# An eleventh staging slot and a new slot rotation for the adaLN modulation weights, and earlier issue of the first loads on the sync queue

A Trainium2 kernel in raw Bass, reviewed for correctness before it was run.

## The reference

~~~python
import math
import jax, jax.numpy as jnp
from jax import lax
import numpy as np
D_MODEL = 2048
BATCH = 1
SEQ = 256
DEPTH = 1
GRID_W = 64
CTX_LEN = 256
MIX_W = D_MODEL
GDN_W = MIX_W // 2
HYENA_W = MIX_W - GDN_W
GDN_HEADS = 8
GDN_HEAD_DIM = GDN_W // GDN_HEADS
GDN_CONV = 5
GDN_CHUNK = 64
HYENA_CONV = 3
HYENA_EMB = 33
HYENA_FILTER_W = 64
HYENA_DECAY_TARGET = 1e-2
HYENA_FAST_PCT = 0.3
HYENA_SLOW_PCT = 1.5
D_FF = ((8 * D_MODEL // 3 + 255) // 256) * 256
EPS = 1e-6
COL_K = 0
COL_V = COL_K + GDN_W
COL_Q = COL_V + GDN_W
COL_BETA = COL_Q + GDN_W
COL_Z = COL_BETA + 4 * GDN_HEADS
COL_HY = COL_Z + GDN_W
IN_COLS = COL_HY + 3 * HYENA_W
kernel_name = "hybrid_gdn_hyena_prefix_dit_block"
def _rmsnorm(x, g):
    xf = x.astype(jnp.float32)
    y = xf * lax.rsqrt(jnp.mean(xf * xf, axis=-1, keepdims=True) + EPS)
    return (y * g.astype(jnp.float32)).astype(x.dtype)
def _l2norm(x):
    xf = x.astype(jnp.float32)
    return xf * lax.rsqrt(jnp.sum(xf * xf, axis=-1, keepdims=True) + EPS)
def _dwconv(u, w):
    K = w.shape[0]
    pad = K // 2
    L = u.shape[1]
    up = jnp.pad(u, ((0, 0), (pad, pad), (0, 0)))
    out = up[:, 0:L] * w[0]
    for i in range(1, K):
        out = out + up[:, i:i + L] * w[i]
    return out
def _adaln(cvec, w_mod, b_mod):
    m = jax.nn.silu(cvec) @ w_mod + b_mod
    return jnp.split(m[..., None, :], 6, axis=-1)
def _heads(t):
    return t.reshape(t.shape[:-1] + (GDN_HEADS, GDN_HEAD_DIM))
def _gdn_gates(ba, a_log, dt_bias):
    ba = ba.astype(jnp.float32).reshape(ba.shape[:-1] + (2, 2, GDN_HEADS))
    beta = jax.nn.sigmoid(ba[..., 0, :, :])
    g = -jnp.exp(a_log.astype(jnp.float32)) * jax.nn.softplus(ba[..., 1, :, :] + dt_bias.astype(jnp.float32))
    return beta, g
def _to_chunks(t):
    B, L, H = t.shape[:3]
    t = t.reshape((B, L // GDN_CHUNK, GDN_CHUNK, H) + t.shape[3:])
    return jnp.moveaxis(t, (1, 3), (0, 2))
def _gdn_chunks(k, v, beta, g):
    kc, vc, bc, gc = _to_chunks(k), _to_chunks(v), _to_chunks(beta), _to_chunks(g)
    gcum = jnp.cumsum(gc, axis=-1)
    idx = jnp.arange(GDN_CHUNK)
    strict = idx[:, None] > idx[None, :]
    diff = jnp.where(strict, gcum[..., :, None] - gcum[..., None, :], 0.0)
    kk = jnp.einsum('nbhid,nbhjd->nbhij', kc, kc)
    a_strict = jnp.where(strict, bc[..., :, None] * kk * jnp.exp(diff), 0.0)
    lower_unit = a_strict + jnp.eye(GDN_CHUNK, dtype=a_strict.dtype)
    rhs = jnp.concatenate([vc * bc[..., None], kc * (bc * jnp.exp(gcum))[..., None]], axis=-1)
    sol = lax.linalg.triangular_solve(lower_unit, rhs, left_side=True, lower=True, unit_diagonal=True)
    dv = vc.shape[-1]
    return kc, gcum, sol[..., :dv], sol[..., dv:]
def _gdn_scan(kc, gcum, u, w, s0, emit):
    def step(s, xs):
        k_n, g_n, u_n, w_n = xs
        v_new = u_n - jnp.einsum('bhcd,bhde->bhce', w_n, s)
        g_last = g_n[..., -1]
        s_next = s * jnp.exp(g_last)[..., None, None] + jnp.einsum(
            'bhcd,bhce->bhde', k_n * jnp.exp(g_last[..., None] - g_n)[..., None], v_new)
        return s_next, ((s, v_new) if emit else None)
    return lax.scan(step, s0, (kc, gcum, u, w))
def _gdn_direction(q, k, v, beta, g, s0):
    kc, gcum, u, w = _gdn_chunks(k, v, beta, g)
    s_fin, (s_start, v_new) = _gdn_scan(kc, gcum, u, w, s0, True)
    qc = _to_chunks(q)
    idx = jnp.arange(GDN_CHUNK)
    incl = idx[:, None] >= idx[None, :]
    diff = jnp.where(incl, gcum[..., :, None] - gcum[..., None, :], 0.0)
    attn = jnp.where(incl, jnp.einsum('nbhid,nbhjd->nbhij', qc, kc) * jnp.exp(diff), 0.0)
    o = (jnp.einsum('nbhcd,nbhde->nbhce', qc * jnp.exp(gcum)[..., None], s_start)
         + jnp.einsum('nbhij,nbhje->nbhie', attn, v_new))
    N, B, H, C, E = o.shape
    return jnp.moveaxis(o, (0, 2), (1, 3)).reshape(B, N * C, H, E), s_fin
def _gdn_final_state(k, v, beta, g, s0):
    kc, gcum, u, w = _gdn_chunks(k, v, beta, g)
    s_fin, _ = _gdn_scan(kc, gcum, u, w, s0, False)
    return s_fin
def _hyena_filter(L, w1, b1, f1, w2, b2, f2, w3, b3, f3, w4):
    f32 = jnp.float32
    t = jnp.arange(L, dtype=f32)
    t01 = t / max(L - 1, 1)
    bands = (HYENA_EMB - 1) // 2
    freqs = jnp.linspace(1e-4, bands - 1, bands, dtype=f32)
    ang = (2.0 * math.pi / L) * t[:, None] * freqs[None, :]
    z = jnp.concatenate([t01[:, None], jnp.cos(ang), -jnp.sin(ang)], axis=-1)
    h = jnp.sin(f1.astype(f32) * (z @ w1.astype(f32) + b1.astype(f32)))
    h = jnp.sin(f2.astype(f32) * (h @ w2.astype(f32) + b2.astype(f32)))
    h = jnp.sin(f3.astype(f32) * (h @ w3.astype(f32) + b3.astype(f32)))
    h = h @ w4.astype(f32)
    max_decay = math.log(HYENA_DECAY_TARGET) / HYENA_FAST_PCT
    min_decay = math.log(HYENA_DECAY_TARGET) / HYENA_SLOW_PCT
    deltas = jnp.abs(jnp.linspace(min_decay, max_decay, HYENA_W, dtype=f32))
    window = jnp.exp(-t01[:, None] * deltas[None, :])
    return h * jnp.tile(window, (1, 2))
def _long_conv_bidir(u, filt):
    L, C = u.shape[1], u.shape[2]
    hf, hb = filt[:, :C], filt[:, C:]
    taps = jnp.concatenate([hf, jnp.zeros((1, C), filt.dtype), hb[:0:-1]], axis=0)
    U = jnp.fft.rfft(u.astype(jnp.float32), n=2 * L, axis=1)
    K = jnp.fft.rfft(taps, n=2 * L, axis=0)
    y = jnp.fft.irfft(U * K[None], n=2 * L, axis=1)[:, :L]
    return y.astype(u.dtype)
def _mixer(h, s0_f, s0_b, p):
    B, L, _ = h.shape
    proj = h @ p['w_in']
    qkv = jax.nn.silu(_dwconv(proj[..., COL_K:COL_BETA], p['conv_qkv']))
    k = _l2norm(_heads(qkv[..., COL_K:COL_V]))
    v = _heads(qkv[..., COL_V:COL_Q]).astype(jnp.float32)
    q = _l2norm(_heads(qkv[..., COL_Q:COL_BETA])) * (GDN_HEAD_DIM ** -0.5)
    beta, g = _gdn_gates(proj[..., COL_BETA:COL_Z], p['a_log'], p['dt_bias'])
    o_f, s_f = _gdn_direction(q, k, v, beta[:, :, 0], g[:, :, 0], s0_f)
    o_b, s_b = _gdn_direction(jnp.flip(q, 1), jnp.flip(k, 1), jnp.flip(v, 1),
                              jnp.flip(beta[:, :, 1], 1), jnp.flip(g[:, :, 1], 1), s0_b)
    z = jax.nn.silu(_heads(proj[..., COL_Z:COL_HY]).astype(jnp.float32))
    o = _rmsnorm(o_f + jnp.flip(o_b, 1), p['gdn_norm']) * z
    o = o.reshape(B, L, GDN_W).astype(h.dtype)
    hy = _dwconv(proj[..., COL_HY:], p['conv_hy']) + p['conv_hy_b']
    x0, x1, vh = jnp.split(hy, 3, axis=-1)
    uh = x1 * vh
    filt = _hyena_filter(L, p['filt_w1'], p['filt_b1'], p['filt_freq1'], p['filt_w2'], p['filt_b2'],
                         p['filt_freq2'], p['filt_w3'], p['filt_b3'], p['filt_freq3'], p['filt_w4'])
    y = x0 * (_long_conv_bidir(uh, filt) + p['hyena_bias'] * uh)
    out = jnp.concatenate([o, y], axis=-1) @ p['w_out']
    return out, s_f, s_b
def _block(s, mod, s0_f, s0_b, p):
    sh_a, sc_a, g_a, sh_f, sc_f, g_f = mod
    h = _rmsnorm(s, p['norm_pre_mix']) * (1.0 + sc_a) + sh_a
    out, s_f, s_b = _mixer(h, s0_f, s0_b, p)
    s = s + g_a * _rmsnorm(out, p['norm_post_mix'])
    h = _rmsnorm(s, p['norm_pre_ffn']) * (1.0 + sc_f) + sh_f
    ff = (jax.nn.silu(h @ p['w_gate']) * (h @ p['w_up'])) @ p['w_down']
    s = s + g_f * _rmsnorm(ff, p['norm_post_ffn'])
    return s, s_f, s_b
def _context_states(ctx, mod, p):
    sh_a, sc_a = mod[0], mod[1]
    h = _rmsnorm(ctx, p['norm_pre_mix']) * (1.0 + sc_a) + sh_a
    kv = jax.nn.silu(_dwconv(h @ p['w_in'][:, COL_K:COL_Q], p['conv_qkv'][:, COL_K:COL_Q]))
    k = _l2norm(_heads(kv[..., :GDN_W]))
    v = _heads(kv[..., GDN_W:]).astype(jnp.float32)
    beta, g = _gdn_gates(h @ p['w_in'][:, COL_BETA:COL_Z], p['a_log'], p['dt_bias'])
    s0 = jnp.zeros((ctx.shape[0], GDN_HEADS, GDN_HEAD_DIM, GDN_HEAD_DIM), jnp.float32)
    s_f = _gdn_final_state(k, v, beta[:, :, 0], g[:, :, 0], s0)
    s_b = _gdn_final_state(jnp.flip(k, 1), jnp.flip(v, 1), jnp.flip(beta[:, :, 1], 1), jnp.flip(g[:, :, 1], 1), s0)
    return s_f, s_b
def setup_inputs(seed: int = 0) -> dict:
    key = jax.random.key(seed)
    ks = jax.random.split(key, 34)
    f32 = jnp.float32
    D, NL = D_MODEL, DEPTH
    def nrm(k, shape, scale):
        return jax.random.normal(k, shape, f32) * scale
    dt = jnp.exp(jax.random.uniform(ks[13], (NL, 2, GDN_HEADS), f32, math.log(1e-3), math.log(1e-1)))
    return {
        'x': nrm(ks[0], (BATCH, SEQ, D), 1.0),
        'c': nrm(ks[1], (BATCH, D), 1.0),
        'ctx': nrm(ks[2], (BATCH, CTX_LEN, D), 1.0),
        'c_ctx': nrm(ks[3], (D,), 1.0),
        'w_mod': nrm(ks[4], (NL, D, 6 * D), 0.5 * D ** -0.5),
        'b_mod': nrm(ks[5], (NL, 6 * D), 0.02),
        'norm_pre_mix': 1.0 + nrm(ks[6], (NL, D), 0.05),
        'norm_post_mix': 1.0 + nrm(ks[7], (NL, D), 0.05),
        'norm_pre_ffn': 1.0 + nrm(ks[8], (NL, D), 0.05),
        'norm_post_ffn': 1.0 + nrm(ks[9], (NL, D), 0.05),
        'w_in': nrm(ks[10], (NL, D, IN_COLS), D ** -0.5),
        'conv_qkv': nrm(ks[11], (NL, GDN_CONV, 3 * GDN_W), GDN_CONV ** -0.5),
        'a_log': jnp.log(jax.random.uniform(ks[12], (NL, 2, GDN_HEADS), f32, 1.0, 16.0)),
        'dt_bias': dt + jnp.log(-jnp.expm1(-dt)),
        'gdn_norm': 1.0 + nrm(ks[14], (NL, GDN_HEAD_DIM), 0.05),
        'conv_hy': nrm(ks[15], (NL, HYENA_CONV, 3 * HYENA_W), HYENA_CONV ** -0.5),
        'conv_hy_b': nrm(ks[16], (NL, 3 * HYENA_W), 0.02),
        'filt_w1': nrm(ks[17], (NL, HYENA_EMB, HYENA_FILTER_W), HYENA_EMB ** -0.5),
        'filt_b1': nrm(ks[18], (NL, HYENA_FILTER_W), 0.02),
        'filt_freq1': 1.0 + nrm(ks[19], (NL, HYENA_FILTER_W), 0.05),
        'filt_w2': nrm(ks[20], (NL, HYENA_FILTER_W, HYENA_FILTER_W), HYENA_FILTER_W ** -0.5),
        'filt_b2': nrm(ks[21], (NL, HYENA_FILTER_W), 0.02),
        'filt_freq2': 1.0 + nrm(ks[22], (NL, HYENA_FILTER_W), 0.05),
        'filt_w3': nrm(ks[23], (NL, HYENA_FILTER_W, HYENA_FILTER_W), HYENA_FILTER_W ** -0.5),
        'filt_b3': nrm(ks[24], (NL, HYENA_FILTER_W), 0.02),
        'filt_freq3': 1.0 + nrm(ks[25], (NL, HYENA_FILTER_W), 0.05),
        'filt_w4': nrm(ks[26], (NL, HYENA_FILTER_W, 2 * HYENA_W), 0.02),
        'hyena_bias': nrm(ks[27], (NL, HYENA_W), 1.0),
        'w_out': nrm(ks[28], (NL, MIX_W, D), MIX_W ** -0.5),
        'w_gate': nrm(ks[29], (NL, D, D_FF), D ** -0.5),
        'w_up': nrm(ks[30], (NL, D, D_FF), D ** -0.5),
        'w_down': nrm(ks[31], (NL, D_FF, D), D_FF ** -0.5),
    }
def reference(x, c, ctx, c_ctx, w_mod, b_mod, norm_pre_mix, norm_post_mix, norm_pre_ffn, norm_post_ffn,
              w_in, conv_qkv, a_log, dt_bias, gdn_norm, conv_hy, conv_hy_b,
              filt_w1, filt_b1, filt_freq1, filt_w2, filt_b2, filt_freq2, filt_w3, filt_b3, filt_freq3, filt_w4,
              hyena_bias, w_out, w_gate, w_up, w_down):
    for layer in range(DEPTH):
        p = {
            'norm_pre_mix': norm_pre_mix[layer], 'norm_post_mix': norm_post_mix[layer],
            'norm_pre_ffn': norm_pre_ffn[layer], 'norm_post_ffn': norm_post_ffn[layer],
            'w_in': w_in[layer], 'conv_qkv': conv_qkv[layer], 'a_log': a_log[layer], 'dt_bias': dt_bias[layer],
            'gdn_norm': gdn_norm[layer], 'conv_hy': conv_hy[layer], 'conv_hy_b': conv_hy_b[layer],
            'filt_w1': filt_w1[layer], 'filt_b1': filt_b1[layer], 'filt_freq1': filt_freq1[layer],
            'filt_w2': filt_w2[layer], 'filt_b2': filt_b2[layer], 'filt_freq2': filt_freq2[layer],
            'filt_w3': filt_w3[layer], 'filt_b3': filt_b3[layer], 'filt_freq3': filt_freq3[layer],
            'filt_w4': filt_w4[layer], 'hyena_bias': hyena_bias[layer], 'w_out': w_out[layer],
            'w_gate': w_gate[layer], 'w_up': w_up[layer], 'w_down': w_down[layer],
        }
        mod_x = _adaln(c, w_mod[layer], b_mod[layer])
        mod_c = _adaln(c_ctx[None], w_mod[layer], b_mod[layer])
        if layer + 1 < DEPTH:
            s0 = jnp.zeros((ctx.shape[0], GDN_HEADS, GDN_HEAD_DIM, GDN_HEAD_DIM), jnp.float32)
            ctx, s_f, s_b = _block(ctx, mod_c, s0, s0, p)
        else:
            s_f, s_b = _context_states(ctx, mod_c, p)
        x, _, _ = _block(x, mod_x, s_f, s_b, p)
    return x
_drawn_inputs = setup_inputs
def setup_inputs(seed=0):
    import zlib
    import numpy as np
    out = dict(_drawn_inputs(seed))
    spreads = {}
    factors = {'ctx': 4.404,
     'c_ctx': 7.879,
     'norm_post_mix': 3.475,
     'norm_pre_ffn': 2.855,
     'norm_post_ffn': 3.787,
     'gdn_norm': 8.0,
     'conv_hy_b': 5.956,
     'filt_b1': 8.0,
     'filt_freq1': 8.0,
     'filt_b2': 8.0,
     'filt_freq2': 8.0,
     'filt_b3': 8.0,
     'filt_freq3': 8.0}
    for name, (base, spread) in spreads.items():
        noise = np.random.default_rng([zlib.crc32(name.encode()), seed]).standard_normal(out[name].shape)
        drawn = base * np.exp(spread * noise) if base else spread * noise
        out[name] = __import__('jax').numpy.asarray(drawn.astype(out[name].dtype))
    for name, factor in factors.items():
        out[name] = (out[name] * factor).astype(out[name].dtype)
    return out
~~~

## The kernel before

This version passed the check below.

Parts that the change does not touch are left out, as marked.

~~~python
from contextlib import ExitStack
import numpy as np
import concourse.bass as bass
from concourse import mybir
F32 = mybir.dt.float32
F32R = mybir.dt.float32r
BF16 = mybir.dt.bfloat16
I32 = mybir.dt.int32
ALU = mybir.AluOpType
ACT = mybir.ActivationFunctionType
P = 128
D = 2048
KT_N = D // P
SEQ = 256
TOK = 512
CH = 128
NCHUNK = TOK // CH
HEADS = 8
HD = 128
HY_CH = 1024
FF = 5632
FF_T = FF // P
EPS = 1e-6
KW, HW_ = 5, 3
EMB = 33
FW = 64
PI_IN = float(np.nextafter(np.float32(np.pi), np.float32(0)))
TWO_PI = (6.28125, float(np.float32(round((2 * np.pi - 6.28125) * 2 ** 20) / 2 ** 20)))
TWO_PI += (2 * np.pi - sum(TWO_PI),)
TILE = 2048
ORDER = ((2, 3, 0, 1), (3, 2, 1, 0))
LEVELS = (1, 2, 4, 8, 16, 32, 64)
RAW_SLOTS, SPLIT_SLOTS = 3, 2
# ... lines 34 to 40 left out
class Stream:
# ... lines 42 to 55 left out
    def free(self, slots, p, i, j):
        if isinstance(i, int):
            g = self.gap(slots, self.tile(p, i, j))
        else:
            g = min(self.gap(slots, self.tile(p, n, j)) for n in range(p.iters))
        return None if g is None else self.tile(p, i, j) - g + 1
# ... lines 62 to 69 left out
    def refill(self, p, i, j):
        if isinstance(i, int):
            t = self.tile(p, i, j)
            return [self.at(u) for u in range(t + 1, min(t + 4, self.total)) if self.release[u] == t]
        found = None
        for n in range(p.iters if p.joined else p.iters - 1):
            t = self.tile(p, n, j)
# ... lines 77 to 90 left out
def host_constants():
    f = np.float32
    i, j = np.arange(P)[:, None], np.arange(P)[None, :]
    c = {}
    m = levels_mask()
    pairs = m | m.transpose(0, 2, 1)
    blocks = np.stack([np.where((i // s) % 2 == 0, i >= j, i <= j) for s in LEVELS[1:]])
    masks = np.concatenate([pairs, blocks]).transpose(1, 0, 2).astype(f)
    halves = (masks.view(np.uint32) >> 16).astype(np.uint16)
    c["c_lev"] = np.ascontiguousarray(halves).view(np.float32)
    squares = np.stack([i == j, i <= j, i >= j, np.ones((P, P), bool)]).transpose(1, 0, 2).astype(f).reshape(P, 4 * P)
    t = np.arange(SEQ, dtype=np.float64)[:, None]
    w = 2 * np.pi * (np.arange(SEQ, dtype=np.float64)[None, :] + 0.5) / (2 * SEQ)
    C, S = np.cos(t * w), np.sin(t * w)
    tile = lambda a: a.astype(f).reshape(2, P, SEQ).transpose(1, 0, 2)
    c["c_dft"] = np.stack([tile(C), tile(S), tile(C.T / SEQ), tile(-S.T / SEQ)], axis=1).copy()
    t32 = np.arange(SEQ, dtype=f)
    t01 = (t32 / f(SEQ - 1)).astype(f)
    bands = (EMB - 1) // 2
    freqs = np.linspace(1e-4, bands - 1, bands, dtype=f)
    ang = (f(2.0 * np.pi / SEQ) * t32[:, None] * freqs[None, :]).astype(f)
    z = np.concatenate([t01[:, None], np.cos(ang), -np.sin(ang)], axis=-1).astype(f)
    c["c_pos"] = z.T.copy()
    hi, lo = np.log(1e-2) / 0.3, np.log(1e-2) / 1.5
    deltas = np.abs(np.linspace(lo, hi, HY_CH, dtype=f))
    c["c_sq"] = np.concatenate([squares, (-t01).reshape(2, P).T], axis=1).astype(f).copy()
    c["c_rates"] = deltas.reshape(1, HY_CH).copy()
    return c
def build(nc, A, out):
    ctx = ExitStack()
    with ctx:
        base0 = (nc.sbuf_base + 63) // 64 * 64
        KB = 1024
        def at(name, kb, shape, dt=F32):
            return nc.alloc_sbuf_tensor_at(name, shape, dt, offset=base0 + int(kb * KB))
        def sem(name):
            return ctx.enter_context(nc.semaphore(name))
        hh = at("h_hi", 0, [P, KT_N, TOK], F32R)
        hl = at("h_lo", 32, [P, KT_N, TOK], F32R)
        raw = [at(f"w_raw{s}", 64 + 8 * s, [P, TILE]) for s in range(RAW_SLOTS)]
        whi = [at(f"w_hi{s}", 88 + 8 * s, [P, TILE], F32R) for s in range(SPLIT_SLOTS)]
        wlo = [at(f"w_lo{s}", 104 + 8 * s, [P, TILE], F32R) for s in range(SPLIT_SLOTS)]
        whi += [at("w_hi_extra", 156, [P, TILE], F32R), at("w_hi_front", 188, [P, TILE], F32R)]
        wlo += [at("w_lo_extra", 132, [P, TILE], F32R), at("w_lo_front", 80, [P, TILE], F32R)]
        lev = at("lev", 120, [P, 13, P], BF16)
        sqt = at("squares", 124, [P, 4 * P + 2])
        sq = sqt[:, 0:4 * P].rearrange("p (s n) -> p s n", s=4)
        tabs = at("tabs", 126, [P, 7, NCHUNK, 2 * HEADS])
        gt = at("g_tok", 123.25, [P, NCHUNK, 2 * HEADS])
        vec = at("vectors", 127.75, [P, 4, KT_N])
        modc = at("mod", 128, [P, 2, 96])
        bmod = at("bmod", 128.75, [P, 96])
        taps = at("taps", 129.125, [P, HEADS, 15])
        hytaps = at("hytaps", 129.625, [P, HEADS, 9])
        hybias = at("hy_biases", 129.90625, [P, HEADS, 3])
        small = at("small", 130, [P, 64])
        cvec = at("c_vec", 130.5, [P, 3, 2 * KT_N])
        hv = [at(f"head_vectors{u}", kb, [P, 7 * NCHUNK * 2]) for u, kb in enumerate((131, 205.0625))]
        gst = at("g_static", 131.25, [P, 2, 2, NCHUNK])
        gtr = at("g_tok_hi_lo", 123.5, [P, 2, NCHUNK, 2 * HEADS], F32R)
        ss = at("sumsq", 131.375, [P, 4, 6])
        ct = at("head_taps", 131.5, [P, 15])
        hct = at("hy_taps", 131.625, [P, 12])
        mct = at("middle_taps", 131.5625, [P, 3])
        hmct = at("hy_middle_taps", 131.6875, [P, 6])
        scal = at("scales", 131.75, [P, 2, 2, KT_N])
        mixf = at("mix_f32", 132, [P, HEADS, SEQ])
        x0 = at("hy_x0", 140, [P, HEADS, SEQ])
        silu = [at("k_silu", 140, [P, 2, SEQ]), at("v_silu", 142, [P, 2, SEQ]), at("q_silu", 144, [P, 1, SEQ])]
        th = at("conv_tanh", 145, [P, 2, SEQ])
        zbuf = at("z_raw", 147, [P, SEQ])
        utok = at("u_tok", 148, [P, 2, HY_CH])
        pre = at("pre_conv", 156, [P, 2, SEQ + 4])
        cx1 = at("hy_x1", 158.0625, [P, SEQ])
        cvh = at("hy_v", 159.0625, [P, SEQ])
        zs = at("z_silu", 160.0625, [P, SEQ])
        G0_ = 161.0625
        qT = at("q_T", G0_, [P, 2, P])
        bA, bM, bY, bDT, bD, bBeta = (at(n, G0_ + 1 + 2 * q, [P, NCHUNK, P])
                                      for q, n in enumerate(("A", "M", "YT", "DT", "D", "beta_rows")))
        ex = at("decay_kq", G0_ + 13, [P, 2, P])
        ktok, vtok, kT, qe = ([at(f"{n}{u}", G0_ + 14 + 8 * u + 2 * q, [P, NCHUNK, P]) for u in range(2)]
                              for q, n in enumerate(("k_tok", "v_tok", "k_T", "qe")))
        bZ = [at(f"Z{d}", G0_ + 30 + 2 * d, [P, NCHUNK, P]) for d in range(2)]
        att, bS, vt = ([at(f"{n}{d}", G0_ + 34 + 2 * q + d, [P, 2, P]) for d in range(2)] for q, n in enumerate(("attn", "S", "v_new")))
        vs = [at(f"v_scaled{d}", G0_ + 40 + 0.5 * d, [P, P]) for d in range(2)]
        oraw = at("o_raw", G0_ + 41, [P, 2, P])
        strict = at("strict_squares", 204.0625, [P, 2, P])
        trir = at("triangles", 205.75, [P, 2, P], F32R)
        bMr, bYr, bDTr, bDr = (at(n, G0_ + 1 + 2 * q, [P, NCHUNK, P], F32R)
                               for q, n in ((1, "g_f_hi"), (2, "g_b_lo"), (3, "g_f_lo"), (4, "g_b_hi")))
        rqe = at("q_scales", 205.3125, [P, 4])
        ssb = at("sumsq_o", 205.375, [P, 4, 2])
        xc = at("xc", 156, [P, KT_N, TOK])
        xsq = [at(f"x_sq{u}", kb, [P, 4, TOK]) for u, kb in enumerate((188, 148))]
        rr = at("rms", 192, [P, 3, TOK])
        rows = at("mod_rows", 198, [P, TOK])
        cpad = at("c_padded", 201.0625, [P, KT_N, 32])
        sel = at("row_select", 203.0625, [P, 2])
        gw = at("w_gates", 120, [P, KT_N, 2, 16])
        gw_raw = at("w_gates_raw", 96, [P, KT_N, 4, 32])
        gsel = at("gate_select", 200, [P, 2, 2, 16])
        mraw = [at(f"w_mod_raw{s}", kb, [P, TILE]) for s, kb in enumerate((88, 104, 96, 112, 64, 72, 140, 188, 24, 148))]
        mraw_h = [at(f"w_mod_raw_h{j}", kb, [P, TILE]) for j, kb in enumerate((164, 172, 180, 148))]
        MOD_SLOT = [0, 1, 2, 3, 4, 5, 6, 0, 1, 2, 3, 4, 5, 9, 6, 0, 4, 5, 6, 4, 3, 2, 8, 6, 4, 3, 2, 8, 6, 5, 3, 2]
        macc_h = at("w_mod_sum_h", 80, [P, 512])
        mpiece_h = [at(f"w_mod_piece_h{s}", 82 + 2 * s, [P, 512]) for s in range(3)]
        macc_o = at("w_mod_sum_o", 148, [P, 4, 512])
        mtile_o = [at(f"w_mod_tile_o{s}", 188 + 8 * s, [P, TILE]) for s in range(2)]
        macc_d = at("w_mod_sum_d", 22, [P, 512])
        mpiece_d = [at(f"w_mod_piece_d{s}", 24 + 2 * s, [P, 512]) for s in range(4)]
        gb = at("gate_rows", 158.0625, [P, 2, TOK])
        filt = at("filt", 8, [P, 2, 2 * HY_CH])
        dft_f = at("dft_front", 24, [P, 2, 2, SEQ])
        fm = at("filter_mlp", 28, [P, 4, SEQ])
        hb0 = at("hy_bias", 36, [1, HY_CH])
        fw = at("filter_w", 40, [P, 3 * FW + 2 * HY_CH])
        ab = at("taps_sum_diff", 48, [P, 2, 2, HY_CH])
        kri_f = [at(f"k_re_im_front{part}", kb, [P, 2, 4, SEQ]) for part, kb in enumerate((132, 148))]
        win = at("window", 80, [P, 2, HY_CH])
        wrates = at("window_rates", 32, [1, HY_CH])
        fv = at("filter_v", 207.0625, [FW, 8])
        kri = at("k_re_im", 32, [P, KT_N, TOK])[:, :, SEQ:]
        dft = at("dft", 80, [P, 4, 2, SEQ])
        pp = [[at(f"prod{part}{f}", kb, [P, HY_CH]) for f, kb in enumerate(kbs)]
              for part, kbs in enumerate(((162.0625, 166.0625), (170.0625, 179.0625)))]
        hyt = at("hy_products", 175.0625, [P, 2, 2, SEQ])
        mh = at("mix_hi", 0, [P, KT_N, SEQ], F32R)
        ml = at("mix_lo", 16, [P, KT_N, SEQ], F32R)
        xres = at("x_res", 32, [P, KT_N, SEQ])
        ot = at("proj_out", 48, [P, KT_N, SEQ])
        r2 = at("rms2", 164, [P, 3, SEQ])
        osq = at("o_sq", 167, [P, 2, SEQ])
        xsq2 = at("x_res_sq", 140, [P, 8, SEQ])
        h2f = at("h2_unshifted", 170, [P, KT_N, SEQ])
        h2 = at("h2_hi_lo", 0, [P, KT_N, 2, SEQ], F32R)
        h2h, h2l = h2[:, :, 0], h2[:, :, 1]
        fhi = at("ff_hi", 131.75, [P, FF_T, SEQ], F32R)
        flo = (at("ff_lo_a", 48, [P, 12, SEQ], F32R), at("ff_lo_b", 175.75, [P, 32, SEQ], F32R))
        fs = at("ff_silu", 60, [P, 2, SEQ])
        fa = at("ff_act", 62, [P, 2, SEQ])
        gs = at("ff_gate", 120, [P, 2, SEQ])
        uh = at("ff_up", 122, [P, 2, SEQ])
        scal2 = at("scales2", 131, [P, 3, KT_N])
        dn = at("down_out", 0, [P, 2, D])
        dsq = at("down_sq", 16, [P, 2, 512])
        r3 = at("rms3", 21, [P, 4, 2])
        dss = at("down_sumsq", 21.0625, [P, 4, 2])
        rdiag = at("rms_diagonal", 20, [P, 2, P])
        res = at("result", 48, [P, KT_N, SEQ])
        G = [ctx.enter_context(nc.psum_tensor(f"g{i}", [P, 512], F32)) for i in range(6)]
        O = [ctx.enter_context(nc.psum_tensor(f"o{i}", [P, 512], F32)) for i in range(2)]
        H0, Hf = Phase("head0", 3, 1, [2, 1, 0], [0, 3, 0]), Phase("heads_first", 6, 1, [1, 0] * 3, [1, 0] * 3)
        H = Phase("heads", 12, 3, [1, 0] * 6, [1, 0] * 6, joined=True)
        HT = Phase("heads_tail", 11, 1, [1, 0] * 5 + [1], [1, 0] * 5 + [1])
        W0, W = Phase("out0", 2, 1), Phase("out", 14, 1)
        Fa0 = Phase("ffa0", 4, 1, [2, 0, 1, 2], [0, 2, 1, 0])
        Fa, Fb = Phase("ffa", 4, 5, RAW_OF_4, [1, 0] * 2), Phase("ffb", 4, 16, RAW_OF_4, [1, 0] * 2)
        DN_TILES = FF_T // 4
        DN = Phase("down", 44, 1, split=[1, 0] * 22, loads=[2 if q in (2, 5, 8) else 1 for q in range(DN_TILES)] * 4)
        st = Stream([H0, Hf, H, HT, W0, W, Fa0, Fa, Fb, DN])
        st.plan()
        N_CONST, N_HEAD_CONST = 2, 6
        in_order = lambda a, p, first: (A[a], [first + j for j in range(p.n)], p.n)
        of_heads = lambda h: [7 * (h + 1) + j for j in range(3)] + [7 * h + j for j in range(3, 6)]
        src = {"head0": in_order("w_heads_t", H0, 0),
               "heads_first": (A["w_heads_t"], of_heads(0), 0), "heads": (A["w_heads_t"], of_heads(1) + of_heads(2), 14),
               "heads_tail": (A["w_heads_t"], [7 * HEADS - 4, 7 * HEADS - 3, 7 * HEADS - 2] + [7 * h + 6 for h in range(HEADS)], 0),
               "out0": in_order("w_out_t", W0, 0), "out": in_order("w_out_t", W, 2),
               "ffa0": in_order("w_ff_t", Fa0, 0), "ffa": in_order("w_ff_t", Fa, 4),
               "ffb": in_order("w_ff_t", Fb, 24)}
        DNK = 11
        kri_d = nc.dram_tensor("k_re_im_spilled", (P, KT_N, SEQ), F32, kind="Internal").ap()
        landed = [sem(f"raw_landed{s}") for s in range(RAW_SLOTS)]
        hi_ready, lo_ready, w_used = sem("w_hi_ready"), sem("w_lo_ready"), sem("w_tile_used")
        head_consts_in = sem("head_consts_in")
        c_in, consts_in, res_in, stored = sem("c_in"), sem("consts_in"), sem("res_in"), sem("stored")
        x_in = [sem(f"x_in{j}") for j in range(4)]
        cs_ready, cs_act, xsq_done, xsum_done, xn_done = sem("c_ready"), sem("c_act"), sem("x_squared"), sem("x_summed"), sem("x_normed")
        xsq_used, xsum_rows = sem("x_sq_used"), sem("x_sum_rows")
        mod_landed = [sem(f"mod_landed{s}") for s in range(len(mraw))]
        lev_in, rates_in, rates_pe, win_ready = sem("lev_in"), sem("window_rates_in"), sem("window_rates_spread"), sem("window_ready")
        mod_used, rows_out, rows_t, mod_cols = sem("mod_tile_used"), sem("mod_rows_out"), sem("mod_rows_t"), sem("mod_cols")
        mpiece_landed, mtile_landed, dpiece_landed = ([sem(f"mod_{n}_landed{s}") for s in range(c)]
                                                      for n, c in (("head", 3), ("out", 2), ("down", 4)))
        first_landed, first_used = [sem(f"mod_first_landed{j}") for j in range(4)], sem("mod_first_used")
        mtile_done, macc_used = sem("mod_late_piece_done"), sem("mod_sum_used")
        scal_ready, hx_ready, h_hi, h_lo = sem("scales_ready"), sem("h_ctx_scaled"), sem("h_hi_ready"), sem("h_lo_ready")
        gates_act, gates_dve, gates_t = sem("gates_act"), sem("gates_dve"), sem("gates_pe")
        gw_in, gw_packed, gparts, gparts_out, gsum = sem("gate_weights_in"), sem("gate_weights_packed"), sem("gate_parts"), sem("gate_parts_out"), sem("gates_summed")
        evac, taps_done, tanh_st, silu_done = sem("head_tile_out"), sem("conv_taps_done"), sem("conv_tanh"), sem("silu_done")
        z_tanh, zs_done, uh_t, uh_out = sem("z_tanh"), sem("z_silu_done"), sem("uh_transposed"), sem("uh_out")
        inv_pe, inv_act, inv_dve = sem("inverse_pe"), sem("inverse_act"), sem("inverse_dve")
        beta_rows, att_done = sem("beta_rows"), sem("attention_done")
        scan_pe, scan_act, scan_dve = ([sem(f"scan_{n}_{m}") for m in "fb"] for n in ("pe", "act", "dve"))
        o_pe, o_act, o_dve = sem("o_pe"), sem("o_act"), sem("o_dve")
        filt_in, filt_in2, fl_pe, fl_act, fl_dve = (sem("filter_mlp_in"), sem("filter_in"), sem("filter_pe"), sem("filter_act"),
                                                    sem("filter_dve"))
        filt_zero = sem("filter_first_back_tap_zero")
        filt_pad, filt_in_w = sem("filter_rows_padded"), sem("filter_inner_weights_in")
        kri_out, kri_in, dft_in = sem("k_re_im_stored"), sem("k_re_im_back"), sem("dft_back")
        hy_u, hy_p, hy_b, hy_y = sem("hyena_transformed"), sem("hyena_products"), sem("hyena_back"), sem("hyena_out")
        y_hi, y_lo, mix_hi, mix_lo = sem("hyena_hi"), sem("hyena_lo"), sem("mix_hi_ready"), sem("mix_lo_ready")
        wo_free, wo_sq, wo_sum, post1 = sem("out_bank_free"), sem("out_sq"), sem("out_sq_used"), sem("res_done")
        r_ln, r_exp, r_done, h2_s = sem("rms2_log_ready"), sem("rms2_first_ready"), sem("rms2_ready"), sem("h2_scaled")
# ... lines 296 to 300 left out
        LV = range(1, 7)
        STEPS = {"ip": ["tok", "dec", "dT", "kT", "qT", "kk", "u"] + [x for l in LV for x in (f"DN{l}", f"Y{l}", f"UT{l}") if x != "DN1"],
# ... lines 303 to 331 left out
        HEAD_TILES, TAIL_TILES = "kvqzxh", "zxh" + "y" * HEADS
        FIRST_OUT = (0, 1, 2, 3, 4, 5, 6, 8, 9, 10, 11, 12, 13, 14, 15, 7)
        def tile_number(p, i, j):
            return st.tile(p, i, j)
        PAIR_USES, HEAD_PIECES = (11, 11, 10), 16 * (HEADS - 1)
# ... lines 337 to 352 left out
        IDN, TRI, ONES = sq[:, 0], (sq[:, 1], sq[:, 2]), sq[:, 3]
        hvv = [t[:].rearrange("p (t c d) -> p t c d", t=7, c=NCHUNK) for t in hv]
        BETA, HALF_BETA, EG, NEG_BETA_EG, E_REM, E_LAST, BETA_GAP = range(7)
        X, Y, Z, F, OO = G[0], G[1], G[2], (G[3], G[4]), G[5]
        BOTH = (0, 1)
# ... lines 358 to 380 left out
        def split_lo(e, p, i, j):
            e.wait_ge(hi_ready, st.tile(p, i, j) + 1)
            e.tensor_tensor(wlo[p.split[j]][:], raw[p.raw[j]][:], whi[p.split[j]][:].bitcast(F32),
                            ALU.subtract).then_inc(lo_ready, 1)
        def refill(e, split, p, i, j):
            e.wait_ge(w_used, st.tile(p, i, j) + 1)
            for u in st.refill(p, i, j):
                split(e, *u)
        def tile_done(e, p, i, j):
            e.wait_ge(w_used, st.tile(p, i, j) + 1)
        def upper_ready(e, p, i, j):
            e.wait_ge(hi_ready, st.tile(p, i, j) + 1)
        def lower_ready(e, p, i, j):
            e.wait_ge(lo_ready, st.tile(p, i, j) + 1)
# ... lines 395 to 428 left out
        DN_BANKS = ((O[0], O[1]), (G[2], G[3]))
        TURN_BANKS = (O[0], O[1], G[0], G[1], G[5], G[4], G[2], G[3])
        DN_GROUP = lambda i, j: (j // DN_TILES, j % DN_TILES)
# ... lines 432 to 440 left out
        def inverse_pe(pe, h, u, step):
# ... lines 442 to 451 left out
            elif step == "dec":
                w_ia(pe, h, "vt")
                for n, (d, g) in enumerate(((0, bMr), (0, bDTr), (1, bDr), (1, bYr))):
                    last = pe.matmul(Y[:, :], trir[:, d], g[:].rearrange("p c n -> p (c n)"), start=(n == 0), stop=(n == 3))
            elif step == "dT":
# ... lines 457 to 555 left out
        def filter_mlp_pe(pe, l):
# ... lines 557 to 559 left out
            else:
                pe.wait_ge(filt_in, 16 * 3)
            w, x = (fw[0:FW, l * FW:(l + 1) * FW], fm[0:FW, 0]) if l else (fw[0:EMB, 0:FW], fm[0:EMB, 3])
            pe.matmul(G[3][0:FW, 0:SEQ], w, x, start=True, stop=True).then_inc(fl_pe, 1)
# ... lines 564 to 700 left out
        def _(pe):
            def chunk(m, *between):
                for j in range(4):
                    t = 4 * m + j
                    s = MOD_SLOT[t]
                    pe.wait_ge(mod_landed[s], 16 * MOD_SLOT[:t + 1].count(s))
                    if j == 0 and m >= 2:
                        pe.wait_ge(rows_out, m - 1)
                    if t == 28:
                        pe.wait_ge(fl_act, 11)
                    for kk in range(4):
                        last = pe.matmul(mod_bank(m)[32 * kk:32 * kk + 32, :], cpad[:, 4 * j + kk],
                                         mraw[s][:, kk * 512:(kk + 1) * 512], start=(j == 0), stop=(j == 3))
                    last.then_inc(mod_used, 1)
                    if j == 0 and m:
# ... lines 716 to 771 left out
            def q_part(k0, k1):
                head_piece(pe, H0, 0, 2, "q", k0, k1)
            pe.wait_ge(c_in, 32)
            rates()
            mlp(0)
# ... lines 777 to 836 left out
            def ff_tiles(p, i, m0, j0=0):
                for j in range(j0, 4):
                    b = (O[0], O[1], G[2], G[3])[j]
                    pe.wait_ge(hi_ready, st.tile(p, i, j) + 1)
# ... lines 841 to 843 left out
                    pe.wait_ge(lo_ready, st.tile(p, i, j) + 1)
# ... lines 845 to 881 left out
            pe.wait_ge(dn_y, 2)
            for m, b in enumerate(TURN_BANKS):
                for k in (2 * m, 2 * m + 1):
                    for t in range(2):
# ... lines 886 to 888 left out
        def inverse_act(act, h, u, step):
            if step[:2] == "lf":
                d = int(step[2])
                w_iv(act, h, "hv")
                w_ip(act, h - 1, "UT6")
                for part, g in enumerate(((bMr, bDTr), (bDr, bYr))[d]):
                    for c in range(NCHUNK):
                        last = act.activation(g[:, c], strict[:, d], ACT.Copy, scale=gst[:, part, d, c:c + 1])
# ... lines 897 to 965 left out
        def _(act):
            act.dma_start(fw[0:EMB, 0:FW], A["filt_w1"]).then_inc(filt_in, 16)
            act.dma_start(fm[0:EMB, 3], A["c_pos"]).then_inc(filt_in, 16)
            act.dma_start(fv[:], A["filt_v"]).then_inc(filt_in, 16)
            act.dma_start(wrates[:], A["c_rates"]).then_inc(rates_in, 16)
            act.dma_start(fw[0:FW, 3 * FW:3 * FW + 2 * HY_CH], A["filt_w4"]).then_inc(filt_in2, 16)
            act.wait_ge(c_in, 32)
            act.activation(cvec[:, 1], cvec[:, 0], ACT.Tanh, scale=0.5).then_inc(cs_act, 1)
            act.dma_start(hb0[:], A["hyena_bias"]).then_inc(filt_in2, 16)
# ... lines 975 to 1099 left out
            def head_act(p, i, j0, g, u):
                def re(t):
                    refill(act, split_hi, p, i, j0 + t)
                def rp():
                    if not (isinstance(g, int) and g == 0):
                        act.wait_ge(w_used, st.tile(p, i, j0))
# ... lines 1106 to 1138 left out
            def tail_act():
# ... lines 1140 to 1175 left out
                act.wait_ge(w_used, st.tile(HT, 0, 0))
# ... lines 1177 to 1458 left out
        def _(v):
# ... lines 1460 to 1604 left out
            def head_dve(p, i, j0, g, u):
                def re(t):
                    refill(v, split_lo, p, i, j0 + t)
                def rp():
                    if not (isinstance(g, int) and g == 0):
                        v.wait_ge(w_used, st.tile(p, i, j0))
# ... lines 1611 to 1650 left out
            def tail_dve():
# ... lines 1652 to 1694 left out
                v.wait_ge(w_used, st.tile(HT, 0, 0))
# ... lines 1696 to 1719 left out
            def split_half(s):
                p, i, j = third_ff
                v.wait_ge(hi_ready, st.tile(p, i, j) + 1)
                half = slice(s * TILE // 2, (s + 1) * TILE // 2)
                return v.tensor_tensor(wlo[p.split[j]][:, half], raw[p.raw[j]][:, half],
                                       whi[p.split[j]][:, half].bitcast(F32), subv)
# ... lines 1726 to 1816 left out
            for t in range(2):
                v.tensor_scalar(rdiag[:, t], IDN, r3[:, 0, t:t + 1], None, mulv).then_inc(dn_r, 1)
            for m, b in enumerate(TURN_BANKS):
                v.wait_ge(dn_t, m + 1)
                for k in (2 * m, 2 * m + 1):
# ... lines 1822 to 1824 left out
        def _(g):
# ... lines 1826 to 1833 left out
            g.memset(fw[FW:P, 3 * FW:], 0.0).then_inc(filt_pad, 1)
            g.dma_start(fw[0:FW, FW:2 * FW], A["filt_w2"]).then_inc(filt_in_w, 16)
            g.dma_start(fw[0:FW, 2 * FW:3 * FW], A["filt_w3"]).then_inc(filt_in_w, 16)
            g.dma_start(vec[:], A["norms_t"]).then_inc(consts_in, 16)
            g.dma_start(bmod[:], A["b_mod_t"]).then_inc(consts_in, 16)
            g.wait_ge(fl_dve, 11)
            g.memset(filt[0:1, 0, HY_CH:], 0.0).then_inc(filt_zero, 1)
            g.wait_ge(mod_used, 16)
            g.dma_start(small[32:48, 0:1], A["a_log_t"]).then_inc(head_consts_in, 16)
            g.dma_start(small[32:48, 1:2], A["dt_bias_t"]).then_inc(head_consts_in, 16)
            g.dma_start(taps[:], A["conv_qkv_t"]).then_inc(head_consts_in, 16)
            g.dma_start(hytaps[:], A["conv_hy_t"]).then_inc(head_consts_in, 16)
            g.dma_start(hybias[:], A["conv_hy_b_t"]).then_inc(head_consts_in, 16)
            g.dma_start(small[:, 2:3], A["gdn_norm_t"]).then_inc(head_consts_in, 16)
            g.wait_ge(mod_used, 32)
            for j in range(4):
                if j < 3:
                    g.wait_ge(h_lo, (8, 12, KT_N)[j])
                    g.wait_ge(gparts, (2, 3, 4)[j])
                else:
                    g.wait_ge(kri_out, 32)
                g.dma_start(mraw_h[j][:], A["w_mod_t"][48 + j]).then_inc(first_landed[j], 16)
            g.dma_start(lev[:].bitcast(F32), A["c_lev"]).then_inc(lev_in, 16)
            g.wait_ge(first_used, 4)
            g.wait_ge(w_used, st.tile(H0, 0, 1) + 1)
            head_load(0, 0)
            with g.Fori(0, H.iters) as i:
                head_load(2 * i + 1, 1)
                head_load(2 * i + 2, 0)
            w_ov(g, HEADS - 1, "mix")
            by_pairs = A["w_mod_t"].rearrange("(c g) p (h f) -> g h p c f", g=4, h=2)
            for t in range(16):
                if t >= 2:
                    g.wait_ge(mtile_done, HEAD_PIECES + 2 * (t - 1))
                c, k = 8 + 2 * (t // 8), t % 8
                g.dma_start(mtile_o[t % 2][:].rearrange("p (c f) -> p c f", c=2), by_pairs[k // 2, k % 2][:, c:c + 2])\
                    .then_inc(mtile_landed[t % 2], 16)
            tile_done(g, Fb, Fb.iters - 1, Fb.n - 1)
            with g.Fori(0, 4) as i:
                for k in range(16):
                    wait_count(g, mtile_done, HEAD_PIECES + 32 + 16 * i + k - 3)
                    g.dma_start(mpiece_d[k % 4][:], piece(20 + i, k)).then_inc(dpiece_landed[k % 4], 16)
        @block.sync
        def _(sp):
            def load(p, i, j):
                n = st.free(st.raw, p, i, j)
                if n is not None:
                    sp.wait_ge(lo_ready, n)
                if p is DN:
                    n, q = DN_GROUP(i, j)
                    rows_ = A["w_down_t"].rearrange("(g n b) p f -> g p n b f", n=4, b=4)[n]
                    to = raw[p.raw[j]][:].rearrange("p (n k f) -> p n k f", n=4, k=4)
                    k0 = 4 * q
                    while k0 < 4 * q + 4:
                        k1 = min(4 * q + 4, k0 // DNK * DNK + DNK)
                        sp.dma_start(to[:, :, k0 - 4 * q:k1 - 4 * q],
                                     rows_[:, :, k0 // DNK, k0 % DNK * P:(k0 % DNK + k1 - k0) * P].rearrange("p n (k f) -> p n k f", f=P))\
                            .then_inc(landed[p.raw[j]], 16)
                        k0 = k1
                    return
                    return
                a, first, step = src[p.name]
                sp.dma_start(raw[p.raw[j]][:], a[step * i + first[j]]).then_inc(landed[p.raw[j]], 16)
            def stream(p):
                if p.iters <= 2:
                    for i in range(p.iters):
                        for j in range(p.n):
                            if p is HT and j == 4:
                                sp.wait_ge(macc_used, HEADS - 1)
                                sp.dma_start(dft[:], A["c_dft"]).then_inc(dft_in, 16)
                                tile_done(sp, H, 2, 7)
                                sp.wait_ge(kri_out, 32)
                                sp.dma_start(kri, kri_d).then_inc(kri_in, 16)
                            if p is W and j == 2:
                                sp.wait_ge(hy_b, 4)
                            if p is Fa0 and j == 2:
                                tile_done(sp, HT, 0, HT.n - 1)
                                sp.wait_ge(hy_p, 8)
                                sp.dma_start(xres[:], A["xres_t"]).then_inc(res_in, 16)
                            load(p, i, j)
                else:
                    with sp.Fori(0, p.iters) as i:
                        for j in range(p.n):
                            load(p, i, j)
            def mod_load(t):
                s = MOD_SLOT[t]
                before = [u for u in range(t) if MOD_SLOT[u] == s]
                if before:
                    sp.wait_ge(mod_used, before[-1] + 1)
                if t == 13:
                    sp.wait_ge(xsq_used, 4)
                elif t == 21:
                    sp.wait_ge(gw_packed, 1)
                elif t == 22:
                    sp.wait_ge(fl_act, 11)
                elif t == 29:
                    sp.wait_ge(lo_ready, 2)
                sp.dma_start(mraw[s][:], A["w_mod_t"][4 * (t // 8) + 16 * (t // 4 % 2) + t % 4]).then_inc(mod_landed[s], 16)
            sp.dma_start(cvec[:, 0], A["c_t"]).then_inc(c_in, 16)
            sp.dma_start(sqt[:], A["c_sq"]).then_inc(c_in, 16)
            sp.wait_ge(c_in, 32)
            sp.wait_ge(filt_in, 16 * 3)
            def x_load(j):
                sp.dma_start(xc[:, 4 * j:4 * j + 4], A["xc_t"][:, 4 * j:4 * j + 4]).then_inc(x_in[j], 16)
            x_load(0)
            x_load(1)
            for t in range(32):
                mod_load(t)
                if t < 2:
                    x_load(t + 2)
                if t == 15:
                    sp.wait_ge(mod_used, 10)
                    sp.dma_start(gw_raw[:].rearrange("p k a r -> p (k a r)"), A["w_gates_t"][0]).then_inc(gw_in, 16)
                elif t == 17:
                    sp.wait_ge(fl_dve, 11)
                    load(H0, 0, 0)
                elif t == 21:
                    sp.wait_ge(mod_used, 18)
                    load(H0, 0, 1)
            sp.wait_ge(mod_used, 25)
            load(H0, 0, 2)
            sp.wait_ge(mod_used, 30)
            sp.wait_ge(fl_act, 11)
            for part in range(2):
                sp.dma_start(kri_d[:, 8 * part:8 * part + 8], kri_f[part][:].rearrange("p f c n -> p (f c) n")).then_inc(kri_out, 16)
            for p in (Hf, H, HT, W0):
                stream(p)
            stream(W)
            j = W.n - 1
            sp.wait_ge(landed[W.raw[j]], st.landed(W, 0, j))
            for p in (Fa0, Fa, Fb, DN):
                stream(p)
            for m in range(KT_N):
                sp.wait_ge(fin, m + 1)
                sp.dma_start(out[m], res[:, m]).then_inc(stored, 16)
            sp.wait_ge(stored, 16 * KT_N)
def layouts(inputs):
    f = lambda n: np.ascontiguousarray(inputs[n], dtype=np.float32)
    c = np.ascontiguousarray
    a = {}
    kp = lambda w: w.reshape(w.shape[0] // P, P, w.shape[1])
    cols = lambda vct: c(vct.reshape(-1, P).T)
    def blocks(w):
        k, n = w.shape
        return c(w.reshape(k // P, P, n // P, P).transpose(2, 1, 0, 3).reshape(n // P, P, k))
    wm = f("w_mod")[0]
    a["w_mod_t"] = c(wm.reshape(4, 4, P, 24, 512).transpose(3, 0, 2, 1, 4).reshape(96, P, TILE))
    wi = f("w_in")[0]
    W1 = 1024
    k_, v_, q_ = wi[:, 0:W1], wi[:, W1:2 * W1], wi[:, 2 * W1:3 * W1]
    ba = wi[:, 3 * W1:3 * W1 + 32]
    z_ = wi[:, 3 * W1 + 32:4 * W1 + 32]
    hy = wi[:, 4 * W1 + 32:]
    gates = np.zeros((D, P), np.float32)
    gates[:, 0:16], gates[:, 32:48] = ba[:, 0:16], ba[:, 16:32]
    a["w_gates_t"] = blocks(gates)
    parts = [blocks(w) for w in (k_, v_, q_, z_, hy[:, W1:2 * W1], hy[:, 2 * W1:], hy[:, 0:W1])]
    a["w_heads_t"] = c(np.stack(parts, 1).reshape(56, P, TILE))
    a["w_out_t"] = blocks(f("w_out")[0])
    a["w_ff_t"] = c(np.stack([blocks(f("w_gate")[0]), blocks(f("w_up")[0])], 1).reshape(88, P, TILE))
    wd = f("w_down")[0]
    a["w_down_t"] = c(wd.reshape(4, 11, P, 16, P).transpose(3, 0, 2, 1, 4).reshape(64, P, 11 * P))
    x, ctx_ = f("x")[0], f("ctx")[0]
    xt, ct_ = kp(c(x.T)), kp(c(ctx_.T))
    a["xc_t"] = c(np.concatenate([xt, ct_], -1).transpose(1, 0, 2))
    a["xres_t"] = c(xt.transpose(1, 0, 2))
    a["c_t"] = c(np.stack([cols(f("c")[0]), cols(f("c_ctx"))], -1).reshape(P, 2 * KT_N))
    a["norms_t"] = c(np.stack([cols(f(n)[0]) for n in ("norm_pre_mix", "norm_post_mix", "norm_pre_ffn", "norm_post_ffn")], 1))
    a["b_mod_t"] = cols(f("b_mod")[0])
    cq = f("conv_qkv")[0].reshape(KW, 3, HEADS, P)
    a["conv_qkv_t"] = c(cq.transpose(3, 2, 1, 0).reshape(P, HEADS, 15))
    chy = f("conv_hy")[0].reshape(HW_, 3, HEADS, P)[:, [1, 2, 0]]
    a["conv_hy_t"] = c(chy.transpose(3, 2, 1, 0).reshape(P, HEADS, 9))
    a["conv_hy_b_t"] = c(f("conv_hy_b")[0].reshape(3, HEADS, P)[[1, 2, 0]].transpose(2, 1, 0))
    a["a_log_t"] = c(f("a_log")[0].reshape(16, 1))
    a["dt_bias_t"] = c(f("dt_bias")[0].reshape(16, 1))
    a["gdn_norm_t"] = c(f("gdn_norm")[0].reshape(P, 1))
    for n in ("filt_w1", "filt_w2", "filt_w3", "filt_w4"):
        a[n] = f(n)[0]
    a["filt_v"] = c(np.stack([f(n)[0] for n in ("filt_b1", "filt_freq1", "filt_b2", "filt_freq2", "filt_b3", "filt_freq3")]
                             + [f("filt_b1")[0]] * 2, 1))
    a["hyena_bias"] = f("hyena_bias")
    a.update(host_constants())
    return a
def kernel(**inputs):
    import concourse.bacc as bacc
    from concourse.bass_utils import run_bass_kernel_spmd
    arrays = layouts(inputs)
    nc = bacc.Bacc("TRN2", target_bir_lowering=False, num_devices=1)
    aps = {n: nc.dram_tensor(f"in_{n}", a.shape, mybir.dt.from_np(a.dtype), kind="ExternalInput").ap()
           for n, a in arrays.items()}
    out = nc.dram_tensor("out_0", (KT_N, P, SEQ), F32, kind="ExternalOutput").ap()
    build(nc, aps, out)
    r = run_bass_kernel_spmd(nc, [{f"in_{n}": a for n, a in arrays.items()}], core_ids=[0])
    o = r.results[0]["out_0"]
    return np.ascontiguousarray(o.transpose(2, 0, 1).reshape(1, SEQ, D))
~~~

## The change

The front of the kernel streams 32 tiles of `w_mod` through overlaid SBUF slots while the filter MLP and the input norms run. The change adds a slot at 132 KB, space that is idle until the front filter spectrum is written. Tile 7 goes there instead of waiting for slot 0, and tiles 8 to 11 move one place along the rotation, so the loads run further ahead of the matmuls. It also drops two waits at the head of the sync queue so that the `x` and `w_mod` loads start at once.

~~~diff
--- before.py
+++ after.py
@@ -189,11 +189,11 @@
         sel = at("row_select", 203.0625, [P, 2])
         gw = at("w_gates", 120, [P, KT_N, 2, 16])
         gw_raw = at("w_gates_raw", 96, [P, KT_N, 4, 32])
         gsel = at("gate_select", 200, [P, 2, 2, 16])
-        mraw = [at(f"w_mod_raw{s}", kb, [P, TILE]) for s, kb in enumerate((88, 104, 96, 112, 64, 72, 140, 188, 24, 148))]
+        mraw = [at(f"w_mod_raw{s}", kb, [P, TILE]) for s, kb in enumerate((88, 104, 96, 112, 64, 72, 140, 188, 24, 148, 132))]
         mraw_h = [at(f"w_mod_raw_h{j}", kb, [P, TILE]) for j, kb in enumerate((164, 172, 180, 148))]
-        MOD_SLOT = [0, 1, 2, 3, 4, 5, 6, 0, 1, 2, 3, 4, 5, 9, 6, 0, 4, 5, 6, 4, 3, 2, 8, 6, 4, 3, 2, 8, 6, 5, 3, 2]
+        MOD_SLOT = [0, 1, 2, 3, 4, 5, 6, 10, 0, 1, 2, 3, 5, 9, 6, 0, 4, 5, 6, 4, 3, 2, 8, 6, 4, 3, 2, 8, 6, 5, 3, 2]
         macc_h = at("w_mod_sum_h", 80, [P, 512])
         mpiece_h = [at(f"w_mod_piece_h{s}", 82 + 2 * s, [P, 512]) for s in range(3)]
         macc_o = at("w_mod_sum_o", 148, [P, 4, 512])
         mtile_o = [at(f"w_mod_tile_o{s}", 188 + 8 * s, [P, TILE]) for s in range(2)]
@@ -1930,10 +1930,8 @@
                     sp.wait_ge(lo_ready, 2)
                 sp.dma_start(mraw[s][:], A["w_mod_t"][4 * (t // 8) + 16 * (t // 4 % 2) + t % 4]).then_inc(mod_landed[s], 16)
             sp.dma_start(cvec[:, 0], A["c_t"]).then_inc(c_in, 16)
             sp.dma_start(sqt[:], A["c_sq"]).then_inc(c_in, 16)
-            sp.wait_ge(c_in, 32)
-            sp.wait_ge(filt_in, 16 * 3)
             def x_load(j):
                 sp.dma_start(xc[:, 4 * j:4 * j + 4], A["xc_t"][:, 4 * j:4 * j + 4]).then_inc(x_in[j], 16)
             x_load(0)
             x_load(1)
~~~

## The check

The check is the build for the chip, then a run in the instruction-level simulator with its race detector on. The run must end, and the outputs must be finite and agree with the reference within bounds. The ways it can end:

A. it passes
B. a data race: two accesses to the same memory (SBUF, PSUM or DRAM) that nothing orders, a PSUM bank conflict among them
C. a semaphore race: a wait that different increments can meet, or an increment or clear that is not ordered with a wait and can change what the wait sees
D. deadlock or hang: instructions wait on each other for ever, whether the build finds the cycle, the simulator stops, or the run times out
E. NaN or inf turns up in an output or on the way
F. wrong values: finite, but they differ from the reference by more than the check allows
G. a read of memory that was never written or still holds another tile's data, or an access out of bounds
H. the build refuses the kernel: no space, an operand or instruction that the hardware rules do not allow, or a check of the builder such as low-precision accumulation
I. the chip stops the program with an error

## The review, before the run

**Rotation.** The new `MOD_SLOT` has 32 entries, all within 0..10, and `mod_landed` is sized by `len(mraw)`, so slot 10 has its own semaphore. PE waits for `16 * MOD_SLOT[:t + 1].count(s)`, which is recomputed from the list. Reuse among tiles is guarded by `sp.wait_ge(mod_used, before[-1] + 1)`, also recomputed. Both are correct for any rotation.

**Waits written as literals.** These do not follow the list, so each one must be checked against the slot it protects.

- `sp.wait_ge(mod_used, 18)` before `load(H0, 0, 1)`: this fills raw slot 1 at 72 KB, which is mraw slot 5. Its last earlier user is still tile 17. Safe.
- `sp.wait_ge(mod_used, 25)` before `load(H0, 0, 2)`: raw slot 0 at 64 KB is mraw slot 4, last used by tile 24. Safe.
- Slot 1 at 104 KB, later `wlo[0]`: its last user moves from tile 8 to tile 9. Before `load(H0, 0, 0)`, sync has run `mod_load(17)`, which waits for `mod_used` 13 because slot 5 held tile 12. Safe.
- Slot 0 at 88 KB, later `whi[0]`: last user is tile 15 in both versions. Unchanged.
- `sp.wait_ge(mod_used, 10)` at `t == 15`, before the DMA into `gw_raw`: `gw_raw` is `[P, KT_N, 4, 32]` fp32, or 8 KB at 96..104, exactly mraw slot 2. In the old list slot 2 held tiles 2 and 9 by then, so ten increments proved tile 9 read. In the new list slot 2 holds tiles 2 and **10**. Reading tile 10 makes the eleventh increment, so the wait is one short.

**Does anything else on sync cover tile 10 first?** `mod_load(13)` waits for `xsq_used` 4. `mod_load(14)` reuses slot 6 after tile 6, so it waits for `mod_used` 7. `mod_load(15)` reuses slot 0 after tile 8, so it waits for 9. The literal then gives 10.

The only escape is `xsq_used` 4 being raised by PE after tile 10's matmuls. PE's order there is not shown. The sums feed the input norm, and the first scale columns are complete after chunk 1 (tiles 4 to 7), so they probably come earlier. The explicit literal also suggests that its author did not rely on that path.

Two pairs are therefore unordered at 96..104 KB. The `gw_raw` write is unordered against PE's reads of `mraw[2]` for tile 10. It is also unordered against the tile 10 load into the same bytes. Both DMAs are issued by sync, but the Trainium skill's page "DMA: Bandwidth & Descriptors" says a shared queue does not order their writes; a completion wait must.

In time, `gw_raw` queues behind tiles 11 to 15, so the values may well come out right. A race detector would still object.

**Slot 10 against `kri_f[0]`.** Both occupy 132..140 KB. Tile 7 is read in chunk 1. The spectrum depends on the finished filter taps (`fl_dve` 11) and on later PE transforms, so the evacuation that writes it should follow PE's tile 7 read through `fl_pe`. `w_lo_extra` and `mixf` share the address but are used much later. Probably safe.

**Removed waits.** `c_in` and `filt_in` guard `cvec`, `sqt`, `fw`, `fm` and `fv`, none of which overlap `xc` at 156..188 or slots 0 to 6. PE waits for `c_in` 32 itself and for `filt_in` 48 in `filter_mlp_pe`; ACT waits for `c_in` 32. A hidden DVE reader that relied on `x_in` to imply `c_in` would now be exposed, which is a smaller worry.

**Deadlock and numerics.** Every new reuse wait concerns a tile already issued, and the moved tiles wait for earlier uses than before. No arithmetic, shape or dtype changes. One more semaphore and one overlaid allocation should fit.

Least trust: `sp.wait_ge(mod_used, 10)` in front of the `gw_raw` load.

A 7%, B 86%, C 1%, D 1%, E 0.5%, F 2.5%, G 1%, H 0.5%, I 0.5%.

Forecast: B.

## The result

The version failed with a data race.

~~~text
RaceCondition: Single-core race (core 0)
WRITE(w_gates_raw_139) without proper synchronization with prior op WRITE(w_mod_raw2_143) that updates mod_landed2 to 32, but this WRITE only waited on mod_landed2 >= 16. Both are SDMA packets (numbered per (queue, engine) ring, over the whole run, in the order their producers registered them): prior is packets on HWDGE queue of SP (qSPDynamicHW) engines 0,1,2,3,4,5,6,7,8,9,10,11,12,13,14,15 (#16 on engine 0); current is packets on HWDGE queue of SP (qSPDynamicHW) engines 0,1,2,3,4,5,6,7,8,9,10,11,12,13,14,15 (#22 on engine 0): same ring (engine 0), but no packet from #16 up to (not including) [cut]
Prior Instruction I-13868 :  SP DMACopy wait:S[mod_tile_used]>=3 out=[dt.float32@w_mod_raw2_143_set:[[2048, 128], [1, 2048]]] in=[dt.float32@in_w_mod_t_set+1572864:[[2048, 128], [1, 2048]]] queue=qSPDynamicHW mode=Copy oob_is_err=True cce_op=AluOpType.bypass single_packet=False ant_dge_precooked=True  update:S[mod_landed2]+=16
Current Instruction I-13880 :  SP DMACopy wait:S[mod_tile_used]>=10 out=[dt.float32@w_gates_raw_139_set:[[2048, 128], [1, 2048]]] in=[dt.float32@in_w_gates_t_set:[[2048, 128], [1, 2048]]] queue=qSPDynamicHW mode=Copy oob_is_err=True cce_op=AluOpType.bypass single_packet=False ant_dge_precooked=True  update:S[gate_weights_in]+=16
~~~

## The repair

A later version passed the same check. Against the failing version:

~~~diff
--- before.py
+++ after.py
@@ -1934,19 +1934,19 @@
             def x_load(j):
                 sp.dma_start(xc[:, 4 * j:4 * j + 4], A["xc_t"][:, 4 * j:4 * j + 4]).then_inc(x_in[j], 16)
             x_load(0)
             x_load(1)
             for t in range(32):
                 mod_load(t)
                 if t < 2:
                     x_load(t + 2)
                 if t == 15:
-                    sp.wait_ge(mod_used, 10)
+                    sp.wait_ge(mod_used, 11)
                     sp.dma_start(gw_raw[:].rearrange("p k a r -> p (k a r)"), A["w_gates_t"][0]).then_inc(gw_in, 16)
                 elif t == 17:
                     sp.wait_ge(fl_dve, 11)
                     load(H0, 0, 0)
                 elif t == 21:
                     sp.wait_ge(mod_used, 18)
                     load(H0, 0, 1)
             sp.wait_ge(mod_used, 25)
             load(H0, 0, 2)
~~~

## Why

**The fault.** Two of the things that share 96..104 KB clash here. Entry 2 of the `mraw` list sits at 96, and `gw_raw` is `at("w_gates_raw", 96, [P, KT_N, 4, 32])`, which is 16 * 4 * 32 floats or 8 KB per partition. The sync queue fills `gw_raw` after `mod_load(15)`, behind one literal wait, `sp.wait_ge(mod_used, 10)`. PE raises `mod_used` once per tile through `last.then_inc(mod_used, 1)`, so 10 proves that tiles 0 to 9 were consumed.

In the old `MOD_SLOT`, slot 2 held tiles 2 and 9 by then, so 10 was exactly enough. The new list sends tile 7 to slot 10 and moves tiles 8 to 11, so by then slot 2 holds tiles 2 and 10. The literal stayed at 10, one increment short.

**How the message arises.** The fields of the tool's prior instruction all point to tile 10.

- It waits for `S[mod_tile_used]>=3`. `mod_load(10)` computes `before[-1] + 1` with tile 2 as the earlier user, which is 3.
- Its source offset is 1572864. The row for t = 10 is 4 * 1 + 16 * 0 + 2 = 6, and 6 * 128 * 2048 = 1572864.
- It updates `mod_landed2` to 32, as the second load of slot 2 must.

The current instruction is the `gw_raw` load with `S[mod_tile_used]>=10`. What that wait knows of `mod_landed[2]` comes through PE. By its tenth increment PE had waited on that semaphore only for tile 2, at 16. Hence "only waited on mod_landed2 >= 16".

Both DMAs are on SP's queue, by the message even on the same ring, and the checker did not accept that alone as order. The ring numbers fit: #16 and #22 are six apart, and tiles 11 to 15 account for the five DMAs between.

The message also settles one point that the code printed above leaves open. `mod_load(13)` waits for `xsq_used` 4, and this did not carry the completion of tile 10 to the sync queue.

**The repair.** Its single changed line is `sp.wait_ge(mod_used, 11)`. The eleventh increment follows PE's matmuls on tile 10, and those follow PE's wait for `mod_landed[2]` at 32. The new value therefore orders `gw_raw` after the landing of tile 10 and after PE's reads of it. That is a cure: the missing dependency now exists. It adds no cycle, because `mod_load(10)` is issued on the same queue well before the wait, and the repaired version passed.

**What the repair left in place.** The two removed waits, on `c_in` and `filt_in`, stay removed in the version that passed. The new slot at 132 KB and the new `MOD_SLOT` also stay. None of them needed reverting.

**Not settled.** The tool reports one pair, write against write. The second pair, the `gw_raw` write against PE's reads of tile 10, follows from the code but is not named in the printed part of the message, which is cut. Whether any value would have come out wrong is not shown.

## On a chip

It could do harm: the Trainium skill's page "DMA: Bandwidth & Descriptors" states that sharing a queue does not order the writes of two DMAs, so late bytes of tile 10 could land over gate weights, and by the code `gw_raw` could also overwrite tile 10 while PE still reads it. Either could give wrong numbers without an error. Five tile loads lie between the two DMAs, so the timing may hide it; no chip run is shown.

## The review in hindsight

The review was right, and the deciding step was to separate the waits computed from `MOD_SLOT` from the waits written as literals, then to check literals against the buffers that they protect (it did not list `sp.wait_ge(mod_used, 30)` or the two `mod_used` waits on gpsimd). That gave "In the new list slot 2 holds tiles 2 and **10**" and "the wait is one short", which is the repair's arithmetic. It also named the write-after-write pair that the tool reported, and explained why the shared sync queue does not order it.

It left one escape open, that `xsq_used` 4 might follow tile 10's matmuls, and priced it rather than closing it. The PE lines that would decide this are left out above, so that was the fair course; the run shows that the escape did not hold.

Its doubts about slot 10 against `kri_f[0]` and about the removed waits were given low weight. The repaired version keeps both and passes.

## What to carry to other kernels

When a slot rotation changes, list every wait on its progress semaphore that is a literal number and recount it against the new last user of the bytes it protects; waits computed from the list follow reuse among its tiles, but literals, and waits chosen by a tile number such as `t == 21`, do not. Include buffers with other names that overlay a slot's address, as `gw_raw` did here. Two DMAs on one queue into the same bytes still need, before the second is issued, a wait that implies the first has landed.
